# A change to a kernel

A Trainium2 kernel in raw Bass. Each change is traced through the code before it is run; then its result is given, and at the end why.

## The inputs

From the reference program:

~~~python
D_MODEL = 1024
BATCH = 1
SEQ = 512
DEPTH = 1
D_MIX = D_MODEL
D_LRU = D_MIX // 2
D_CONV = D_MIX - D_LRU
LRU_HEADS = 8
LRU_HEAD_DIM = D_LRU // LRU_HEADS
LRU_CONV_WIDTH = 4
LRU_C = 8.0
LRU_A_MIN = 0.9
LRU_A_MAX = 0.999
CONV_GROUPS = 8
CONV_GROUP_DIM = D_CONV // CONV_GROUPS
CONF_KERNEL = 31
PEER_HEADS = 8
PEER_N_KEYS = 128
PEER_N_EXPERTS = PEER_N_KEYS ** 2
PEER_D_QUERY = 256
PEER_HALF = PEER_D_QUERY // 2
PEER_TOPK = 16
PEER_BLOCK = 128
EPS = 1e-6
DEPTH_2 = 2
N_A_LAYERS = (DEPTH_2 + 1) // 2
N_B_LAYERS = DEPTH_2 - N_A_LAYERS
HEAD_DIM = 64
N_HEADS = D_MODEL // HEAD_DIM
N_KV = 4
GQA_R = N_HEADS // N_KV
KV_DIM = N_KV * HEAD_DIM
NUM_BUCKETS = 32
MAX_DISTANCE = 2048
CMP_BLOCK = 32
CMP_STRIDE = 16
CMP_HIDDEN = 256
SEL_BLOCK = 64
SEL_TOPN = 8
SEL_Q_CHUNK = 16
FORCE_BONUS = 100.0
WIN = 256
BAND_BLOCK = 128
DILATIONS = ((128, 1), (512, 4), (2048, 16))
N_DIL = len(DILATIONS)
FFN_HIDDEN = -(-8 * D_MODEL // (3 * 256)) * 256
RMS_EPS = 1e-6
def setup_inputs(seed=0):
    out = dict(first_inputs(seed))
    for name, value in second_inputs(seed + 1).items():
        if name != "x":
            out[name + "_2"] = value
    return out
def setup_inputs(seed=0):
    import zlib
    import numpy as np
    out = dict(_drawn_inputs(seed))
    spreads = {}
    factors = {'lru_b_rg': 6.112,
     'lru_b_ig': 5.395,
     'beta_lru': 2.999,
     'beta_conv': 2.772,
     'a_b_gate_2': 3.275,
     'a_pe_k_2': 8.0,
     'kv_norm_2': 4.103}
    for name, (base, spread) in spreads.items():
        noise = np.random.default_rng([zlib.crc32(name.encode()), seed]).standard_normal(out[name].shape)
        drawn = base * np.exp(spread * noise) if base else spread * noise
        out[name] = __import__('jax').numpy.asarray(drawn.astype(out[name].dtype))
    for name, factor in factors.items():
        out[name] = (out[name] * factor).astype(out[name].dtype)
    return out
~~~

## The kernel

This version passes the check below. Parts that the changes do not touch are left out, as marked.

~~~python
from contextlib import ExitStack
import numpy as np
import concourse.bass as bass
from concourse import mybir
P = 128
ALU = mybir.AluOpType
ACT = mybir.ActivationFunctionType
F32 = mybir.dt.float32
F32R = mybir.dt.float32r
I32 = mybir.dt.int32
U32 = mybir.dt.uint32
AX_X = mybir.AxisListType.X
T = 512
TT = T // P
D = 1024
DK = D // P
# ... lines 17 to 27 left out
NCMP = (T - 32) // 16 + 1
# ... lines 29 to 55 left out
RING = 4
STREAM = (("w_in", 16, DK), ("w_out", 8, DK), ("w_q", 32, DK), ("a_in", 40, DK), ("a_out", 8, DK),
          ("a_up", 44, DK), ("a_down", 16, 11), ("kv", 12, DK), ("b_q", 24, DK), ("b_out", 8, DK),
          ("b_up", 44, DK), ("b_down", 16, 11))
FIRST_UNIT, FIRST_TILE = {}, {}
_u = _o = 0
for _name, _n, _k in STREAM:
    FIRST_UNIT[_name], FIRST_TILE[_name] = _u, _o
    _u += _n
    _o += _n // 2 if _k == 11 else _n
ARENA = 32000
PAIR = 2
GROUPS = TOPK // PAIR
EARLY_PAIRS, ALL_PAIRS = 4, 7
EARLY_GROUPS, LATE_GROUPS = 68, 176
IN_ORDER = (8, 9, 10, 11, 14, 15, 18, 19, 12, 13, 16, 17) + tuple(range(8))
IN_UNITS = len(IN_ORDER)
DIAGS = 4
POOL_TAPS = (15, 15, 12, 4)
PRODS = 4
# ... lines 76 to 83 stand in the diff
    def __init__(self, eng, sem):
        self.eng, self.sem, self.base, self.k = eng, sem, 0, 0
    def do(self, ins):
        ins.then_inc(self.sem, 1)
        self.k += 1
    def settle(self, apart=None):
        self.eng.wait_ge(self.sem, self.base + self.k)
        if apart:
            apart(self.eng)
    def loop(self, start, end, per):
        return StepLoop(self, start, end, per)
class StepLoop:
    def __init__(self, steps, start, end, per):
        self.s, self.start, self.end, self.per = steps, start, end, per
    def __enter__(self):
        self.before = self.s.base, self.s.k
        self.fori = self.s.eng.Fori(self.start, self.end)
# ... lines 101 to 107 left out
def program(nc, t):
    with ExitStack() as ctx:
# ... lines 110 to 113 left out
        ps = ctx.enter_context(nc.psum_tensor("ps", [P, 8, 512], F32))
# ... lines 115 to 118 left out
        sq = sb("sq", [P, DK, T])
        rstd = sb("rstd", [P, T])
        std = sb("std", [P, T])
        ring = sb("ring", [P, RING, 11 * P])
# ... lines 123 to 130 left out
        arena_at = nc.sbuf_base
# ... lines 132 to 154 left out
        class Pieces:
            def __init__(self, parts):
                self.parts = parts
            def __getitem__(self, at):
                _, x, cols = at
# ... lines 160 to 162 left out
        def bank(b):
            return ps[:, b, :]
# ... lines 165 to 188 left out
        last = ring[:, :, :].rearrange("p a b -> p (a b)")[:, 0:4 * D].rearrange("p (s d) -> p s d", s=2)
# ... lines 190 to 212 left out
        after = a.at
# ... lines 214 to 218 left out
        early = Region(20 * T)
        in_early = [early.take(T - P) for _ in range(15)]
        in_early += [Region(ARENA - (T - P)).take(T - P)] + [ring[:, j, D:D + T - P] for j in range(RING)]
        assert e.at <= ARENA - (T - P)
        wide = Region(early.at)
        w1 = wide.take(2, CMP_POS // 2, 256)
        cin = wide.take(2, CMP_POS // 2, NKV * NCMP)
        a2 = Region(after)
        pA, ptA = a2.take(3, 2 * 928), a2.take(2, 16 * P)
        mxA, denA, invA = a2.take(3, 2, 3), a2.take(3, 2, 3), a2.take(3, 2, 3)
        onehot, rowbuf = low[:, 3, :], skT.rearrange("p a b -> p (a b)")
        tables = Region(ARENA - 4 * 896)
        assert max(a2.at, wide.at) <= tables.at
        tabA = tables.take(2, 2, 896)
        attn = sq
        f = Region()
        scaled, silu, gated = f.take(2, T), f.take(2, T), f.take(2, T)
        sums_f = arena[:, 0:3 * T].rearrange("p (a b) -> p a b", a=3)
        sums_a = sq[:, 2:6, :]
        def rounded(name, at, *shape):
# ... lines 239 to 244 stand in the diff
        w_hi, w_lo = rounded("w_hi", at[2], 2, 11 * P), rounded("w_lo", at[3], 2, 11 * P)
        b = Region()
        qB, kvB, vtokB = b.take(24, T), b.take(12, T), b.take(3, TT, 256)
        ptB = b.take(2, 20 * P)
        pB = Pieces([b.take(2 * 1280), b.take(2 * 1280), kvB.rearrange("p a b -> p (a b)")[:, 6 * T:6 * T + 2 * 1280]])
        mxB, denB, invB = b.take(3, 2, 4), b.take(3, 2), b.take(3, 2)
        tabB = n[:, :, :].rearrange("p a b -> p (a b)").rearrange("p (x y d) -> p x y d", x=2, y=2)
        tabB0 = [x[:, :].rearrange("p (y d) -> p y d", y=2) for x in (std, rstd)]
        x_in = [sem(f"x_in{j}") for j in range(TT)]
        vec_in, const_in, gw_in, onehot_in, rel_in = (sem(x) for x in (
            "vec_in", "const_in", "gw_in", "onehot_in", "rel_in"))
        mix_ready, row_squared, row_added = sem("mix_ready"), sem("row_squared"), sem("row_added")
        prod_ready, pool_added, asq_ready, ix_ready, gelu_ready = (sem(x) for x in (
            "prod_ready", "pool_added", "asq_ready", "ix_ready", "gelu_ready"))
        y_squared, conv_added, yb_ready, lru_added, yl_ready = (sem(x) for x in (
            "y_squared", "conv_added", "yb_ready", "lru_added", "yl_ready"))
        out_added, ffn_ready, tok_scaled = sem("out_added"), sem("ffn_ready"), sem("tok_scaled")
        half_done = sem("half_done")
        w_landed = [sem(f"w_landed{j}") for j in range(RING)]
        unit_done = sem("unit_done")
        tile_drained = sem("tile_drained")
        split_hi, split_lo = sem("split_hi"), sem("split_lo")
        n_split_hi, n_split_lo = sem("n_split_hi"), sem("n_split_lo")
# ... lines 268 to 284 left out
        def wait_tile(eng, o):
            eng.wait_ge(tile_drained, o - 3)
        def apart(dve):
            dve.tensor_copy(held[:, 0:1], held[:, 1:2])
        block = ctx.enter_context(nc.Block())
        hs = [h[:, k, :] for k in range(DK)]
        ns = [n[:, k, :] for k in range(DK)]
        def stream(pe, name, rhs):
            _, units, kt = next(s for s in STREAM if s[0] == name)
            u0, o0 = FIRST_UNIT[name], FIRST_TILE[name]
            def body(i, first=False):
                for j in range(RING):
                    if not first:
                        wait_tile(pe, o0 + RING * i + j)
                    pe.wait_ge(w_landed[j], 16 * (u0 // RING + 1 + i))
                    for k in range(kt):
                        mm = pe.matmul(bank(j), ring[:, j, k * P:(k + 1) * P], rhs[k], start=k == 0, stop=k == kt - 1)
                    mm.then_inc(unit_done, 1)
            if u0 == 0:
                body(0, first=True)
            with pe.Fori(1 if u0 == 0 else 0, units // RING) as i:
# ... lines 306 to 312 stand in the diff
            _, units, kt = next(s for s in STREAM if s[0] == name)
            with pool.Fori(0, units // RING) as i:
                for j in range(RING):
                    pool.wait_ge(split_hi, split_units[name] + RING * i + j + 1)
                    pool.tensor_tensor(w_lo[:, j % 2, 0:kt * P], ring[:, j, 0:kt * P], w_hi[:, j % 2, 0:kt * P],
                                       ALU.subtract).then_inc(split_lo, 1)
        def act_stage(act, name, feed=(), first=None, drain=None, unroll=False):
            _, units, kt = next(s for s in STREAM if s[0] == name)
            u0, rounds = FIRST_UNIT[name], units // RING
            def hi(i, no):
                j = no % RING
                act.wait_ge(w_landed[j], 16 * (u0 // RING + 1 + i + no // RING))
                act.wait_ge(unit_done, u0 + RING * i + no - 1)
                act.copy(w_hi[:, j % 2, 0:kt * P], ring[:, j, 0:kt * P]).then_inc(split_hi, 1)
            def body(i, drain, last=False):
                for j in range(RING):
                    if not last or j + 2 < RING:
# ... lines 330 to 338 left out
            body(0, first)
# ... lines 340 to 346 left out
        GAIN = {x: vec[:, VEC[x + "_g"]:VEC[x + "_g"] + DK] for x in ("a_ffn", "kv", "b_mix", "b_ffn")}
        SQUARES = {"a_mix": 0, "a_ffn": 17, "kv": 25, "b_ffn": 33, "fin2": 41}
        ADDS = {"a_mix": 0, "a_ffn": 15, "kv": 22, "b_ffn": 29, "fin2": 36}
        MEANS = {"mix": 1, "conv": 2, "lru": 3, "tok": 4, "a_mix": 5, "a_ffn": 7, "kv": 8, "b_ffn": 9, "fin2": 10}
        def split_high(act, name, k):
            act.activation(n_hi[:, k, :], hs[k], ACT.Copy, scale=GAIN[name][:, k:k + 1]).then_inc(n_split_hi, 1)
        def split_low(dve, name, k):
            dve.wait_ge(n_split_hi, split_tiles[name] + k + 1)
            dve.scalar_tensor_tensor(out=n_lo[:, k, :], in0=hs[k], scalar=GAIN[name][:, k:k + 1], in1=n_hi[:, k, :],
                                     op0=ALU.mult, op1=ALU.subtract).then_inc(n_split_lo, 1)
# ... lines 357 to 362 left out
            if k >= 2:
                dve.wait_ge(square_added, ADDS[name] + k - 1)
            dve.tensor_tensor(sums_f[:, 0, :], sums_f[:, 0, :], sums_f[:, 1 + k % 2, :], ALU.add).then_inc(square_added, 1)
        def sum_mean(pe, name):
            pe.wait_ge(square_added, ADDS[name] + DK - 1)
            pe.matmul(bank(4), ones_d, sums_f[:, 0, :], start=True, stop=True).then_inc(mean_done, 1)
        def take_root(act, name):
            act.wait_ge(mean_done, MEANS[name])
            act.activation(std[:, :], bank(4), ACT.Sqrt, bias=eps).then_inc(root_done, 1)
        def take_rstd(dve, step, name):
            dve.wait_ge(root_done, MEANS[name])
            step.do(dve.reciprocal(rstd[:, :], std[:, :]))
            step.settle()
        def feed_from(act, name, source):
            ready = residual_ready(act, source)
            def tiles(ks):
                for k in ks:
# ... lines 380 to 386 stand in the diff
            if two and j % 2 == 0:
                pe.wait_ge(tile_drained, o0 + 2 * i + j // 2 - 1)
            elif not two:
                wait_tile(pe, o0 + RING * i + j)
            pe.wait_ge(split_lo, c0 + RING * i + j + 1)
            passes = [(k, w, r) for k in range(kt) for w, r in ((w_hi, hi), (w_hi, lo), (w_lo, hi))]
            if first:
                passes = ([(k, w, hi) for k in range(kt) for w in (w_hi, w_lo)] + [(k, w_hi, lo) for k in range(kt)])
            for no, (k, w, r) in enumerate(passes):
                x, cols = k + kt * (j % 2) if two else k, slice(k * P, (k + 1) * P)
                if first and w is w_hi:
                    pe.wait_ge(n_split_hi if r is hi else n_split_lo, split_tiles[first] + k + 1)
                mm = pe.matmul(bank(j // 2 if two else j), w[:, j % 2, cols], r[:, x, :],
                               start=no == 0 and not (two and j % 2),
                               stop=no == len(passes) - 1 and not (two and not j % 2))
                if read and no % 3 == 2 and k < kt - 1:
                    mm.then_inc(read, 1)
            mm.then_inc(unit_done, 1)
        def stream_split(pe, name, hi, lo, start=0, end=None):
            _, units, kt = next(s for s in STREAM if s[0] == name)
# ... lines 407 to 412 stand in the diff
            kt = next(s for s in STREAM if s[0] == name)[2]
            per, tiles = (2, 2) if kt == 11 else (1, RING)
            for k in ks:
                unit_full(dve, name, k // tiles, per * (k % tiles) + per - 1)
                dve.tensor_tensor(hs[k], bank(k % tiles), hs[k], ALU.add).then_inc(tile_drained, 1)
        def residual_ready(eng, name):
            return lambda k: eng.wait_ge(tile_drained, FIRST_TILE[name] + k + 1)
        def group_std(c):
            return sq[:, LK + c, :]
        def centered(c):
            return bank(4 if c < 3 else 6)
        def group_var(c):
            return bank(5 if c < 3 else 7)
        def conv_part(c):
            return sq[:, LK + c, :]
        pool_ops, prod_used = [0], []
        for c in range(LK):
            prod_used += [pool_ops[-1] + (x // 2 if x < 4 else x - 2) + 1 for x in range(POOL_TAPS[c])]
            pool_ops.append(pool_ops[-1] + POOL_TAPS[c] - 1)
        first_prod = [sum(POOL_TAPS[:c]) for c in range(LK)]
# ... lines 433 to 449 left out
        AU, AO = FIRST_UNIT["a_in"], FIRST_TILE["a_in"]
        QU, QO = FIRST_UNIT["w_q"], FIRST_TILE["w_q"]
# ... lines 452 to 482 left out
        EARLY = P * (TT - 1)
        def gate_logits(pe, tt, ks):
            for k in ks:
                mm = pe.matmul(ps[:, 7, 48 * tt:48 * tt + 48], h[:, k, P * tt:P * tt + P], wg[:, k, :],
                               start=k == 0, stop=k == DK - 1)
            return mm
        def peer_pe(pe):
            def first_query(u):
# ... lines 491 to 493 left out
                pe.wait_ge(w_landed[u % RING], 16 * ((QU + u) // RING + 1))
                for k in range(DK):
                    if u == 0:
                        pe.wait_ge(ffn_ready, k + 1)
                    mm = pe.matmul(ps[:, 2 + hd % 2, P * x:P * x + P], ring[:, u % RING, k * P:(k + 1) * P], n[:, k, 0:P],
                                   start=k == 0, stop=k == DK - 1)
                mm.then_inc(unit_done, 1)
            def first_scores(hd):
# ... lines 502 to 506 left out
                for x in range(2):
                    mm = pe.matmul(ps[:, 4 + hd % 2, P * x:P * x + P], q_first[:, 2 * hd + x, :], skT[:, 2 * hd + x, :],
                                   start=True, stop=True)
                mm.then_inc(scores_full, 1)
            def rest_query(u, k):
                if k == 0:
                    pe.wait_ge(tile_drained, REST_O + u - 1)
                    pe.wait_ge(w_landed[u % RING], 16 * ((REST_U + u) // RING + 1))
                mm = pe.matmul(ps[:, 2 + u % 2, 0:T - P], ring[:, u % RING, k * P:(k + 1) * P], n[:, k, P:T],
                               start=k == 0, stop=k == DK - 1)
                if k == DK - 1:
                    mm.then_inc(unit_done, 1)
            def rest_scores(hd):
                pe.wait_ge(tile_drained, REST_O + 2 * hd + 2)
                pe.wait_ge(scores_drained, PH + 2 * hd)
                for tiles in ((1, 2), (3,)):
                    for tt in tiles:
                        for x in range(2):
                            at = 256 * (tt - tiles[0]) + P * x
                            mm = pe.matmul(ps[:, 4 + tt // 3, at:at + P], qT[:, (2 * hd + x) % 4, P * (tt - 1):P * tt],
                                           skT[:, 2 * hd + x, :], start=True, stop=True)
                    mm.then_inc(scores_full, 1)
# ... lines 529 to 536 left out
            def token_means():
                pe.wait_ge(row_added, 2 * DK - 2)
                for tt in range(TT):
                    mm = pe.matmul(ps[:, 1, tt:tt + 1], sq[:, 0, P * tt:P * tt + P], ones_d[:, 0:1], start=True, stop=True)
                mm.then_inc(mean_done, 1)
# ... lines 542 to 553 left out
            def weighted_rows(no):
# ... lines 555 to 560 left out
                for r in range(PAIR):
                    for q in range(2):
                        mm = pe.matmul(bank(2 * (tt % 2) + q), diag[:, no % DIAGS, r, :],
                                       uvrow[p][r][:, D + 512 * q:D + 512 * q + 512],
                                       start=slot + r == 0, stop=slot + r == SLOTS - 1)
                mm.then_inc(uv_used, 1)
# ... lines 567 to 584 left out
            def early_in(p, k):
                if k == 0:
                    pe.wait_ge(tile_drained, AO + p - 1)
                    pe.wait_ge(w_landed[p % RING], 16 * ((AU + p) // RING + 1))
                if p == 0:
                    pe.wait_ge(in_ready, k + 1)
                mm = pe.matmul(ps[:, p % 2, 0:EARLY], ring[:, p % RING, k * P:(k + 1) * P], n[:, k, 0:EARLY],
                               start=k == 0, stop=k == DK - 1)
                if k == DK - 1:
                    mm.then_inc(unit_done, 1)
# ... lines 595 to 639 left out
        def peer_act(act):
# ... lines 641 to 653 left out
            def keep_first_query(hd):
                act.wait_ge(unit_done, QU + 2 * hd + 2)
                act.copy(q_first[:, 2 * hd:2 * hd + 2, :].rearrange("p a b -> p (a b)"),
                         ps[:, 2 + hd % 2, 0:2 * P]).then_inc(tile_drained, 2)
            def keep_first_scores(hd):
                act.wait_ge(scores_full, hd + 1)
                act.copy(s_all[:, 0, 256 * hd:256 * hd + 256], ps[:, 4 + hd % 2, 0:256]).then_inc(scores_drained, 1)
            def keep_rest_query(u):
                act.wait_ge(unit_done, REST_U + u + 1)
                act.wait_ge(scores_full, PH + 2 * max(0, u // 2 - 1))
                act.copy(qT[:, u % 4, 0:T - P], ps[:, 2 + u % 2, 0:T - P]).then_inc(tile_drained, 1)
            def keep_rest_scores(hd):
                act.wait_ge(scores_full, PH + 2 * hd + 1)
                act.copy(s_all[:, 1:3, 256 * hd:256 * hd + 256],
                         bank(4).rearrange("p (a b) -> p a b", a=2)).then_inc(scores_drained, 1)
                act.wait_ge(scores_full, PH + 2 * hd + 2)
                act.copy(s_all[:, 3, 256 * hd:256 * hd + 256], ps[:, 5, 0:256]).then_inc(scores_drained, 1)
            def keep_tokens():
                for q in range(2 * TT):
                    act.wait_ge(tok_turned, q + 1)
                    act.copy(ntok[:, q // 2, 512 * (q % 2):512 * (q % 2) + 512], bank(6 + q % 2)).then_inc(tok_copied, 1)
# ... lines 675 to 705 left out
            def keep_sum(tt):
                for q in range(2):
# ... lines 708 to 710 left out
                    act.copy(acc[q], bank(2 * (tt % 2) + q)).then_inc(acc_ready, 1)
# ... lines 712 to 716 left out
            def keep_early_in(p):
                act.wait_ge(unit_done, AU + p + 1)
                act.copy(in_early[p], ps[:, p % 2, 0:EARLY]).then_inc(tile_drained, 1)
# ... lines 720 to 744 left out
        def retrieve(dve, step, tt, i):
# ... lines 746 to 780 left out
            dve.tensor_scalar(ex, bestv, bestv[:, 0:1], None, ALU.subtract).then_inc(ex_ready, 1)
# ... lines 782 to 810 left out
        def dot_products(dve, no):
            (tt, _), p = place_of(no), pair_of(no)
# ... lines 813 to 827 left out
        def peer_dve(dve, step):
            dve.wait_ge(root_done, MEANS["tok"])
            dve.reciprocal(tok_scale[:, :], tok_std[:, :]).then_inc(tok_scaled, 1)
            for i in range(2):
                for _ in retrieve(dve, step, 0, i):
# ... lines 833 to 883 left out
        def swiglu_pe(pe, l):
            x = "ab".index(l)
            for j in range(RING):
                split_unit(pe, f"{l}_up", 0, j, n_hi, n_lo, first=None if j else f"{l}_ffn")
# ... lines 888 to 890 left out
            pe.wait_ge(tile_drained, FIRST_TILE[f"{l}_up"] + 2 * FK)
            pe.wait_ge(hid_ready, FK * (x + 1))
            stream_split(pe, f"{l}_down", hid_hi, hid_lo)
        def swiglu_act(act, l):
            o0 = FIRST_TILE[f"{l}_up"]
            def silus(i, j):
                if j % 2 == 0:
                    act.wait_ge(tile_drained, o0 + 4 * i + j + 1)
                    act.activation(silu[:, j // 2, :], scaled[:, j // 2, :], ACT.Silu).then_inc(silu_ready[l], 1)
            act_stage(act, f"{l}_up", feed_from(act, f"{l}_ffn", f"{l}_out"), silus, silus)
            if l == "a":
                act_stage(act, "a_down")
                return
            def last_norm(i, j):
                if j % 2:
                    k = 2 * i + j // 2
                    residual_ready(act, "b_down")(k)
                    take_square(act, "fin2", k)
                    act.activation(ns[k], hs[k], ACT.Copy, scale=col("fin2_g", k)).then_inc(fin_ready, 1)
            act_stage(act, "b_down", first=last_norm, drain=last_norm, unroll=True)
# ... lines 911 to 916 stand in the diff
                    add_square(dve, f"{l}_ffn", k - 1)
            split_low(dve, f"{l}_ffn", 0)
            add_square(dve, f"{l}_ffn", DK - 1)
            for k in range(1, DK):
                split_low(dve, f"{l}_ffn", k)
            take_rstd(dve, step, f"{l}_ffn")
            with dve.Fori(0, FK // 2) as i:
                for pr in range(2):
                    no = 2 * i + pr + 1
                    unit_full(dve, f"{l}_up", i, 2 * pr)
                    dve.tensor_tensor(scaled[:, pr, :], bank(2 * pr), rstd[:, :], ALU.mult).then_inc(tile_drained, 1)
                    unit_full(dve, f"{l}_up", i, 2 * pr + 1)
                    dve.tensor_tensor(gated[:, pr, :], bank(2 * pr + 1), rstd[:, :], ALU.mult).then_inc(tile_drained, 1)
                    dve.wait_ge(silu_ready[l], no)
                    dve.wait_ge(tile_drained, FIRST_TILE[f"{l}_up"] + 4 * i + 2 * pr + 2)
                    dve.tensor_tensor(gated[:, pr, :], gated[:, pr, :], silu[:, pr, :], ALU.mult).then_inc(gated_ready, 1)
                    hi, lo = (y[:, bass.ds(2 * i + pr, 1), :].rearrange("p a t -> p (a t)") for y in (hid_hi, hid_lo))
                    dve.wait_ge(gated_ready, FK * x + no)
                    dve.tensor_copy(hi, gated[:, pr, :]).then_inc(hid_hi_ready, 1)
# ... lines 936 to 941 stand in the diff
            pass
        LA, LB = Layer(), Layer()
        LA.name, LB.name = "a", "b"
        LA.p, LA.pt, LA.mx, LA.den, LA.inv = pA, ptA, mxA, denA, invA
        LB.p, LB.pt, LB.mx, LB.den, LB.inv = pB, ptB, mxB, denB, invB
        for L in (LA, LB):
            (L.scores_ready, L.bank_read, L.max_ready, L.exp_done, L.inv_ready, L.scaled, L.scaled_rest, L.turned,
             L.pt_copied, L.last_copied, L.pv_done, L.o_drained) = (sem(f"{x}_{L.name}") for x in (
                 "scores_ready", "bank_read", "max_ready", "exp_done", "inv_ready", "scaled", "scaled_rest", "turned",
                 "pt_copied", "last_copied", "pv_done", "o_drained"))
            L.tab_in = [sem(f"tab_in_{L.name}{x}") for x in range(2)]
        LA.tab_dmas, LB.tab_dmas = 2, 3
        STEPS = 8 * TT
        PER = 6
        def heads(it):
            gp, r = divmod(it, GR)
            return [(2 * gp + half) * GR + r for half in range(2)]
        class Branch:
# ... lines 960 to 964 left out
        def branches(L, s, half):
# ... lines 966 to 970 left out
            if L is LA:
# ... lines 972 to 997 left out
        def turn_list(L, s):
            sides = [branches(L, s, half) for half in range(2)]
            if L is LA:
# ... lines 1001 to 1004 left out
        def turn_chunks(L, s):
            order, full = turn_list(L, s)
            if L is LB:
# ... lines 1008 to 1010 left out
        def chunk_no(L, s):
            return sum(len(turn_chunks(L, x)) for x in range(s))
        def act_chunks(L, s):
            return sum(len(turn_chunks(L, x)) - (L is LA) for x in range(s))
        def chunk_copied(eng, L, s, c):
            if L is LA and c == len(turn_chunks(L, s)) - 1:
# ... lines 1017 to 1019 left out
        def attn_pe(pe, L):
# ... lines 1021 to 1029 left out
            def turn(s):
                for c, chunk in enumerate(turn_chunks(L, s)):
# ... lines 1032 to 1035 left out
                    other = max(half for half, _ in chunk)
# ... lines 1037 to 1039 left out
                    for x, (_, (at, width, _)) in enumerate(chunk):
                        tr = pe.transpose(ps[0:width, 4 + no % 2, P * x:P * x + P], L.p[:, s % 3, at:at + width], ident)
                    tr.then_inc(L.turned, 1)
            def values(s):
# ... lines 1044 to 1046 left out
                if qt == 0 and L is LA and it >= 2:
                    pe.wait_ge(L.o_drained, it - 1)
                if qt == 0 and L is LB and it:
                    pe.wait_ge(L.o_drained, it)
                order, _ = turn_list(L, s)
                sides = [[(x, b) for x, (half, b) in enumerate(order) if half == side] for side in range(2)]
                for y in range(len(sides[0])):
                    for half in range(2):
                        x, (_, width, v) = sides[half][y]
                        mm = pe.matmul(ps[64 * half:64 * half + 64, out_bank(L, it), P * qt:P * qt + P], v,
                                       L.pt[0:width, s % 2, P * x:P * x + P], start=y == 0, stop=y == len(sides[0]) - 1)
                mm.then_inc(L.pv_done, 1)
# ... lines 1059 to 1066 left out
        def out_bank(L, it):
            return 6 + it % 2 if L is LA else 6
        def copy_chunk(copy, L, s, c, done):
            chunk = turn_chunks(L, s)[c]
            full = sum(width == P for _, (_, width, _) in chunk)
            src, dst = bank(4 + (chunk_no(L, s) + c) % 2), L.pt[:, s % 2, 512 * c:512 * c + P * len(chunk)]
            if full:
                ins = copy(dst[:, 0:P * full], src[:, 0:P * full])
            if full < len(chunk):
                w = chunk[-1][1][1]
                ins = copy(dst[0:w, P * full:P * len(chunk)], src[0:w, P * full:P * len(chunk)])
            ins.then_inc(done, 1)
        def attn_dve(dve, step, L):
            A = L is LA
# ... lines 1081 to 1120 left out
            def scale(s):
# ... lines 1122 to 1128 left out
                else:
                    pr = L.p[:, s % 3, 0:sum(b.width for b in sides[0].values())]
# ... lines 1131 to 1143 left out
        def attn_act(act, L):
            A = L is LA
            def exponentials(s):
# ... lines 1147 to 1151 left out
                for half in range(2):
                    if not A:
                        n_all = sum(b.width for b in sides[half].values())
# ... lines 1155 to 1164 left out
            def copies(s):
                if s >= 2:
                    act.wait_ge(L.pv_done, s - 1)
                for c in range(len(turn_chunks(L, s)) - A):
                    act.wait_ge(L.turned, chunk_no(L, s) + c + 1)
                    copy_chunk(act.copy, L, s, c, L.pt_copied)
            def drain(it):
                act.wait_ge(L.pv_done, TT * (it + 1))
                act.copy(attn[:, it, :].rearrange("p (a t) -> p a t", a=TT),
                         bank(out_bank(L, it)).rearrange("p (a t) -> p a t", a=TT)[:, :, ::-1]).then_inc(L.o_drained, 1)
# ... lines 1175 to 1181 left out
        def attn_pool(pool, L):
            for s in range(STEPS):
                pool.wait_ge(L.inv_ready, s + 1)
                side = branches(L, s, 1)
                if L is LA:
# ... lines 1187 to 1193 left out
        def attn_tables(sp, L):
# ... lines 1195 to 1197 left out
            for it in range(8):
# ... lines 1199 to 1201 left out
                if L is LA:
# ... lines 1203 to 1213 left out
        def turn_values(pe, src, first, groups, turned, copied, banks=(6, 7)):
            for q in range(2 * groups):
# ... lines 1216 to 1218 left out
                for j in range(4):
                    tt, gp = 2 * tp + j // 2, j % 2
                    tr = pe.transpose(ps[:, banks[q % 2], P * j:P * j + P], src[:, first[x] + gp, P * tt:P * tt + P], ident)
                tr.then_inc(turned, 1)
        def copy_values(dve, dst, groups, turned, copied, banks=(6, 7)):
            for q in range(2 * groups):
                x, tp = divmod(q, 2)
                dve.wait_ge(turned, q + 1)
                dve.tensor_copy(dst[:, x, 2 * tp:2 * tp + 2, :], bank(banks[q % 2])).then_inc(copied, 1)
        def drain_unit(dve, name, dst, i, j, scale=None):
            unit_full(dve, name, i, j)
            to = dst[:, bass.ds(RING * i + j, 1), :]
            if scale is None:
                dve.tensor_tensor(to.rearrange("p o t -> p (o t)"), bank(j), rstd[:, :], ALU.mult).then_inc(tile_drained, 1)
            else:
                src, by = (x.rearrange("p (a t) -> p a t", a=TT)[:, :, ::-1] for x in (bank(j), rstd[:, :]))
# ... lines 1235 to 1246 left out
        def layer_a_pe(pe):
# ... lines 1248 to 1251 left out
            for p in range(IN_UNITS):
                pe.wait_ge(w_landed[p % RING], 16 * ((AU + IN_UNITS + p) // RING + 1))
                for k in range(DK):
                    mm = pe.matmul(last_columns(p), ring[:, p % RING, k * P:(k + 1) * P], n[:, k, EARLY:T],
                                   start=k == 0, stop=k == DK - 1)
                mm.then_inc(unit_done, 1)
                if p == 5:
                    pe.wait_ge(square_added, ADDS["a_ffn"])
                    for x in range(2):
                        pe.matmul(bank(4 + x), ones_d, sums_a[:, x, :], start=True, stop=True).then_inc(mean_done, 1)
# ... lines 1262 to 1266 left out
            for kv in range(2):
                pe.wait_ge(cin_ready, kv + 1)
                for tile in range(2):
                    for p in range(CMP_POS // 2):
                        mm = pe.matmul(hidden(kv, tile), w1[:, kv, p, P * tile:P * tile + P],
                                       cin[:, kv, p, :], start=p == 0,
                                       stop=p == CMP_POS // 2 - 1)
                    mm.then_inc(hc_ready, 1)
            pe.wait_ge(tile_drained, AO + IN_UNITS + 12)
            turn_values(pe, proj, (14, 18), 2, vt_turned, vt_copied, (1, 2))
            pe.wait_ge(gl_biased, 1)
            pe.wait_ge(w2_in, 16)
            pe.wait_ge(hg_ready, 4)
            for half in range(2):
                for tile in range(2):
                    pe.matmul(ps[64 * half:64 * half + 64, 4, 0:62], w2[:, 0, tile, :], hg[:, 0, tile, half, :],
                              start=tile == 0, stop=tile == 1)
            for g in range(NKV):
                u, half = divmod(g, 2)
                for tile in range(2):
                    mm = pe.matmul(ps[0:NCMP, 5, 64 * g:64 * g + 64], hg[:, 1, tile, half, NCMP * u:NCMP * u + NCMP],
                                   w2[:, 1, tile, :], start=tile == 0, stop=tile == 1)
            mm.then_inc(cmp_ready, 1)
            pe.wait_ge(gate_ready, 1)
            pe.wait_ge(vt_copied, 4)
            pe.matmul(ps[:, 7, 0:TT * 48], flip, gateA.rearrange("p a b -> p (a b)"), start=True,
                      stop=True).then_inc(gate_flipped, 1)
            pe.wait_ge(cmp_copied, 2)
# ... lines 1295 to 1301 stand in the diff
            act.activation(sums_a[:, 2:4, :].rearrange("p a b -> p (a b)").rearrange("p (k t) -> p k t", k=DK),
                           h[:, :, EARLY:T], ACT.Square).then_inc(square_ready, 1)
            act.wait_ge(mean_done, MEANS["a_mix"])
            act.activation(std[:, :], bank(4), ACT.Sqrt, bias=eps).then_inc(root_done, 1)
            act.wait_ge(ratio_ready, 1)
            act.activation(std[:, :], sums_a[:, 3, :], ACT.Sqrt, bias=eps).then_inc(root_done, 1)
            act.wait_ge(gl_biased, 1)
            act.activation(gateA, gateA, ACT.Sigmoid).then_inc(gate_ready, 1)
            act.wait_ge(tile_drained, AO + IN_UNITS + 10)
            for kv in range(2):
                for tile in range(2):
                    act.wait_ge(hc_ready, 2 * kv + 2)
                    act.activation(hg[:, kv, tile].rearrange("p a b -> p (a b)"), hidden(kv, tile),
                                   ACT.Gelu_apprx_tanh).then_inc(hg_ready, 1)
            act.wait_ge(cmp_ready, 1)
            act.copy(kcmp, ps[:, 4, 0:62]).then_inc(cmp_copied, 1)
            act.copy(vcmp[0:NCMP, :], ps[0:NCMP, 5, 0:256]).then_inc(cmp_copied, 1)
            attn_act(act, LA)
        def layer_a_dve(dve, step):
            dve.wait_ge(peer_added, 2 * TT)
            dve.tensor_tensor(n[:, :, EARLY:T], h[:, :, EARLY:T], spread(in_gain[:, :], P), ALU.mult).then_inc(in_ready, 1)
            dve.wait_ge(square_ready, SQUARES["a_ffn"])
# ... lines 1324 to 1336 left out
            dve.tensor_tensor(ratio, ratio, bank(5), ALU.mult).then_inc(ratio_ready, 1)
# ... lines 1338 to 1344 left out
            def drain_in(p):
                u = IN_ORDER[p]
                for cols, src in ((slice(0, EARLY), in_early[p]), (slice(EARLY, T), last_columns(p))):
                    to, by = proj[:, u, cols], rstd[:, cols]
                    if src is not in_early[p]:
                        dve.wait_ge(unit_done, AU + IN_UNITS + 4 * (p // 4) + 4)
# ... lines 1351 to 1390 left out
            attn_dve(dve, step, LA)
        def layer_a_pool(pool):
            pool.wait_ge(uv_used, ALL_GROUPS)
            pool.dma_start(w1, t["w1"]).then_inc(w1_in, 16)
            attn_pool(pool, LA)
        def layer_a_sp(sp):
# ... lines 1397 to 1399 left out
                              ap=[[CMP_LEN, 16], [ROWLEN, NH], [1, CMP_COLS]])
                sp.dma_start(tcmp[16 * x:16 * x + 16, :, :], src).then_inc(tcmp_in, 16)
            sp.wait_ge(tile_drained, AO + 2 * IN_UNITS)
            attn_tables(sp, LA)
        def layer_b_pe(pe):
            for j in range(RING):
                split_unit(pe, "kv", 0, j, n_hi, n_lo, first=None if j else "kv")
                if j == 0:
                    sum_mean(pe, "kv")
            stream_split(pe, "kv", n_hi, n_lo, start=1, end=2)
            for j in range(RING):
                split_unit(pe, "kv", 2, j, n_hi, n_lo, read=kv_read if j == RING - 1 else None)
            for j in range(RING):
                split_unit(pe, "b_q", 0, j, n_hi, n_lo, first=None if j else "b_mix")
            pe.wait_ge(tile_drained, FIRST_TILE["kv"] + 12)
            turn_values(pe, kvB, (6, 8, 10), 3, vt_turned_b, vt_copied_b)
            stream_split(pe, "b_q", n_hi, n_lo, start=1)
            pe.wait_ge(tile_drained, FIRST_TILE["b_q"] + 24)
# ... lines 1418 to 1424 stand in the diff
                for k in range(DK):
                    if k < DK - 1:
                        act.wait_ge(kv_read, k + 1)
                    else:
                        act.wait_ge(unit_done, FIRST_UNIT["kv"] + 12)
                    split_high(act, "b_mix", k)
            act_stage(act, "b_q", (lambda: None, second_gain, lambda: None))
            attn_act(act, LB)
        def layer_b_dve(dve, step):
            add_residual(dve, "a_down", range(DK - 1))
            for k in range(DK - 1):
                split_low(dve, "kv", k)
                if k:
                    add_square(dve, "kv", k)
            add_residual(dve, "a_down", [DK - 1])
            split_low(dve, "kv", DK - 1)
            add_square(dve, "kv", DK - 1)
# ... lines 1442 to 1445 left out
            for k in range(DK):
                split_low(dve, "b_mix", k)
            drain_unit(dve, "kv", kvB, 2, RING - 1)
            for j in range(RING):
                drain_unit(dve, "b_q", qB, 0, j, -DH ** -0.5)
            copy_values(dve, vtokB, 3, vt_turned_b, vt_copied_b)
            drain_units(dve, "b_q", qB, 1, 6, -DH ** -0.5)
            attn_dve(dve, step, LB)
        def layer_b_pool(pool):
            split_rests(pool, "kv")
            split_rests(pool, "b_q")
            pool.wait_ge(tile_drained, FIRST_TILE["b_q"] + 24)
            attn_pool(pool, LB)
        def layer_b_sp(sp):
            sp.wait_ge(tile_drained, FIRST_TILE["b_down"] - 2 * FK - DK)
            attn_tables(sp, LB)
        @block.sync
        def _(sp):
            def load_x(k):
                sp.dma_start(h[:, 2 * k:2 * k + 2, :], t["x"][:, 2 * k:2 * k + 2, :]).then_inc(x_in[k], 16)
            for name, units, kt in STREAM:
                u0 = FIRST_UNIT[name]
                if name == "a_out":
                    layer_a_sp(sp)
                if name == "b_out":
# ... lines 1471 to 1481 left out
                def load(i, j, first, past=0):
                    if not first:
                        sp.wait_ge(unit_done, u0 + past + RING * i + j - RING + 1)
                    sp.dma_start(ring[:, j, 0:kt * P],
                                 t[name][bass.ds(RING * i + j, 1)].rearrange("u p c -> p (u c)")).then_inc(w_landed[j], 16)
                if u0 == 0:
# ... lines 1488 to 1507 left out
                with sp.Fori(1 if u0 == 0 else 0, units // RING) as i:
# ... lines 1509 to 1515 left out
        def _(pe):
            def project(u):
                if u >= RING:
                    wait_tile(pe, u)
                pe.wait_ge(w_landed[u % RING], 16 * (u // RING + 1))
                for k in range(DK):
                    if u == 0:
                        pe.wait_ge(mix_ready, k + 1)
                    mm = pe.matmul(bank(u % RING), ring[:, u % RING, k * P:(k + 1) * P], ns[k], start=k == 0, stop=k == DK - 1)
                mm.then_inc(unit_done, 1)
# ... lines 1526 to 1535 left out
            def lru_gates():
                pe.wait_ge(gw_in, 32)
                pe.wait_ge(cn_ready, 2)
                for c in range(LK):
                    pe.wait_ge(xc_ready, c + 1)
                    for g in range(4):
                        if 4 * c + g >= 2:
                            pe.wait_ge(gates_read, 4 * c + g - 1)
                        pe.matmul(bank(4 + g % 2), gw[:, 4 * g + c, :], xc[:, c, :], start=True,
# ... lines 1545 to 1548 left out
            pe.matmul(bank(4), ones_d, sq[:, 0, :], start=True, stop=True).then_inc(mean_done, 1)
# ... lines 1550 to 1570 left out
            def out_half(u, x):
                if x == 0 and u < RING:
                    wait_tile(pe, FIRST_TILE["w_out"] + u)
                pe.wait_ge(w_landed[u // 2], 16 * (FIRST_UNIT["w_out"] // RING + 1 + x))
                for k in range(LK):
# ... lines 1576 to 1578 left out
                    mm = pe.matmul(bank(u), ring[:, u // 2, at:at + P], (cacc, gelug)[x][:, k, :],
                                   start=x == 0 and k == 0, stop=x == 1 and k == LK - 1)
                if x:
                    mm.then_inc(unit_done, 1)
                elif u % 2:
                    mm.then_inc(half_done, 1)
            for u in range(DK - 1):
# ... lines 1586 to 1590 left out
                if u == 2:
                    pe.wait_ge(conv_added, LK - 1)
                    pe.matmul(bank(5), ones_l, sq[:, 0, :], start=True, stop=True).then_inc(mean_done, 1)
            pe.wait_ge(lru_added, LK - 1)
            pe.matmul(bank(7), ones_l, sq[:, LK, :], start=True, stop=True).then_inc(mean_done, 1)
# ... lines 1596 to 1606 left out
        def _(act):
# ... lines 1608 to 1617 left out
            act.activation(std[:, :], bank(4), ACT.Sqrt, bias=eps).then_inc(root_done, 1)
# ... lines 1619 to 1646 left out
            def keep_gates(c):
                for g in range(4):
                    act.wait_ge(gates_ready, 4 * c + g + 1)
                    dst, bias = (igate, "b_ig") if g % 2 else (rgate, "b_rg")
                    act.activation(dst[:, g // 2, c, :], bank(4 + g % 2), ACT.Sigmoid,
# ... lines 1652 to 1707 left out
            act.activation(std[:, :], bank(5), ACT.Sqrt, bias=eps).then_inc(root_done, 1)
# ... lines 1709 to 1712 left out
            act.activation(lru_std, bank(7), ACT.Sqrt, bias=eps).then_inc(root_done, 1)
# ... lines 1714 to 1722 left out
        def _(dve):
# ... lines 1724 to 1753 left out
            def drain(u, dst):
                dve.wait_ge(unit_done, u + 1)
                dve.tensor_tensor(dst, bank(u % RING), rstd[:, :], ALU.mult).then_inc(tile_drained, 1)
# ... lines 1757 to 1762 left out
            def conv_taps(c, between={}):
                dve.wait_ge(glu_ready, c + 1)
                part, marks = [bank(6), bank(7)], []
# ... lines 1766 to 1819 left out
            step.do(dve.tensor_scalar(lamw[:, 4, :], lamw[:, 2, :], 1.0, None, ALU.subtract))
# ... lines 1821 to 1893 left out
            for k in range(DK):
                dve.wait_ge(unit_done, FIRST_UNIT["w_out"] + k + 1)
                dve.tensor_tensor(out_scaled[:, k % 2, :], bank(k), rstd[:, :], ALU.mult).then_inc(tile_drained, 1)
                dve.wait_ge(tile_drained, FIRST_TILE["w_out"] + k + 1)
# ... lines 1898 to 1906 left out
            for k in range(DK):
                add_residual(dve, "b_down", [k])
# ... lines 1909 to 1916 left out
        def _(pool):
# ... lines 1918 to 1922 left out
            def conv_adds(c):
# ... lines 1924 to 1927 left out
                for x in range(0, 4, 2):
                    first, second = prod(x), prod(x + 1)
                    pool.tensor_tensor((a, b)[x // 2], first, second, ALU.add).then_inc(pool_added, 1)
# ... lines 1931 to 1993 left out
def layout(i):
# ... lines 1995 to 2013 left out
    return {
# ... lines 2015 to 2030 left out
        "a_out": units(paired(g["a_w_out_2"][0], 0)),
        "a_up": units(g["ffn_w_up_2"][0], up), "a_down": down(g["ffn_w_down_2"][0]),
        "kv": units(kvw), "b_q": units(bq), "b_out": units(paired(g["b_w_out_2"][0], 0)),
        "b_up": units(g["ffn_w_up_2"][1], up), "b_down": down(g["ffn_w_down_2"][1]),
# ... lines 2035 to 2048 left out
~~~

## The check

Each version is built for the chip and then run in the instruction-level simulator with its race detector on. The run must end, and the outputs must be finite and agree with the reference within bounds. A version can fail by a data race, a semaphore race, a deadlock, NaN or inf, wrong values, a read of memory that it has not written, or a refusal by the build. The simulator fills memory that was never written with NaN and refuses most reads of bytes that still belong to an earlier tile.

## Change 1, to the kernel above

~~~diff
--- before.py
+++ after.py
@@ -76,8 +76,9 @@
 HALF_ROWS = 2048
 NROWCHUNK = -(-ROWLEN // 512)
 NCONST = 6 * P + TOPK + 1
-SPLIT = (("a_up", "a_ffn"), ("a_down", None), ("kv", "kv"), ("b_q", "b_mix"),
-         ("b_up", "b_ffn"), ("b_down", None))
+SPLIT = (("a_out", "a_o"), ("a_up", "a_ffn"), ("a_down", None), ("kv", "kv"), ("b_q", "b_mix"),
+         ("b_out", "b_o"), ("b_up", "b_ffn"), ("b_down", None))
+WHOLE_FIRST = ("a_out", "b_out")
 def spread(ap, n):
     return ap.unsqueeze(len(ap.shape)).broadcast_to(list(ap.shape) + [n])
 class Steps:
@@ -239,6 +240,7 @@
             assert at % 32 == 0
             return nc.alloc_sbuf_tensor_at(name, [P, *shape], F32R, offset=at)
         n_hi, n_lo = rounded("n_hi", n_at, DK, T), rounded("n_lo", sq_at, DK, T)
+        o_hi, o_lo = (rounded(x, arena_at + 4 * (3 + y) * T, DK, T) for x, y in (("o_hi", 0), ("o_lo", DK)))
         at = [arena_at + 4 * f.at + 4 * x for x in (0, FK * T)] + [arena_at + 4 * (ARENA - 11 * P * x) for x in (4, 2)]
         assert f.at + 2 * FK * T <= ARENA - 4 * 11 * P and a.at <= ARENA - 4 * 11 * P
         hid_hi, hid_lo = rounded("hid_hi", at[0], FK, T), rounded("hid_lo", at[1], FK, T)
@@ -306,7 +308,7 @@
                 body(i)
         split_units, split_tiles = {}, {}
         for name, norm in SPLIT:
-            split_units[name] = sum(u for x, u, _ in STREAM if x in split_units)
+            split_units[name] = sum(u - (x in WHOLE_FIRST) for x, u, _ in STREAM if x in split_units) - (name in WHOLE_FIRST)
             if norm:
                 split_tiles[norm] = DK * len(split_tiles)
         def split_rests(pool, name):
@@ -380,7 +382,20 @@
                     ready(k)
                     split_high(act, name, k)
                     take_square(act, name, k)
-            return (lambda: tiles(range(DK - 1)), lambda: tiles([DK - 1]), lambda: take_root(act, name))
+            def early():
+                if source not in WHOLE_FIRST:
+                    tiles(range(DK - 1))
+                    return
+                out_high(act, source, 1)
+                for k in range(DK):
+                    if k == 2:
+                        out_high(act, source, 2)
+                    act.copy(o_hi[:, k, :], attn[:, k, :]).then_inc(n_split_hi, 1)
+                for u in range(3, DK):
+                    out_high(act, source, u)
+                    tiles([u - 3])
+                tiles(range(DK - 3, DK - 1))
+            return (early, lambda: tiles([DK - 1]), lambda: take_root(act, name))
         def split_unit(pe, name, i, j, hi, lo, first=None, read=None):
             _, units, kt = next(s for s in STREAM if s[0] == name)
             o0, c0, two = FIRST_TILE[name], split_units[name], kt == 11
@@ -407,6 +422,30 @@
             with pe.Fori(start, units // RING if end is None else end) as i:
                 for j in range(RING):
                     split_unit(pe, name, i, j, hi, lo)
+        def out_project(pe, name, norm):
+            u0 = FIRST_UNIT[name]
+            wait_tile(pe, FIRST_TILE[name])
+            pe.wait_ge(w_landed[0], 16 * (u0 // RING + 1))
+            for k in range(DK):
+                mm = pe.matmul(bank(0), ring[:, 0, k * P:(k + 1) * P], attn[:, k, :], start=k == 0, stop=k == DK - 1)
+            mm.then_inc(unit_done, 1)
+            for u in range(1, DK):
+                split_unit(pe, name, u // RING, u % RING, o_hi, o_lo, first=norm if u == 1 else None)
+        def out_high(act, name, u):
+            u0, j = FIRST_UNIT[name], u % RING
+            act.wait_ge(w_landed[j], 16 * ((u0 + u) // RING + 1))
+            if u >= 3:
+                act.wait_ge(unit_done, u0 + u - 1)
+            act.copy(w_hi[:, u % 2, 0:DK * P], ring[:, j, 0:DK * P]).then_inc(split_hi, 1)
+        def out_rests(pool, name):
+            for u in range(1, DK):
+                pool.wait_ge(split_hi, split_units[name] + u + 1)
+                pool.tensor_tensor(w_lo[:, u % 2, 0:DK * P], ring[:, u % RING, 0:DK * P], w_hi[:, u % 2, 0:DK * P],
+                                   ALU.subtract).then_inc(split_lo, 1)
+        def out_lows(dve, norm):
+            for k in range(DK):
+                dve.wait_ge(n_split_hi, split_tiles[norm] + k + 1)
+                dve.tensor_tensor(o_lo[:, k, :], attn[:, k, :], o_hi[:, k, :], ALU.subtract).then_inc(n_split_lo, 1)
         def unit_full(eng, name, i, j):
             eng.wait_ge(unit_done, FIRST_UNIT[name] + RING * i + j + 1)
         def add_residual(dve, name, ks=range(DK)):
@@ -911,6 +950,7 @@
             take_root(act, "fin2")
         def swiglu_dve(dve, step, l):
             x = "ab".index(l)
+            out_lows(dve, f"{l}_o")
             for k in range(DK):
                 add_residual(dve, f"{l}_out", [k])
                 if k >= 2:
@@ -936,6 +976,7 @@
                     dve.wait_ge(hid_hi_ready, FK * x + no)
                     dve.tensor_tensor(lo, gated[:, pr, :], hi, ALU.subtract).then_inc(hid_ready, 1)
         def swiglu_pool(pool, l):
+            out_rests(pool, f"{l}_out")
             split_rests(pool, f"{l}_up")
             split_rests(pool, f"{l}_down")
         class Layer:
@@ -1295,7 +1336,7 @@
             pe.wait_ge(tile_drained, AO + 2 * IN_UNITS)
             attn_pe(pe, LA)
             pe.wait_ge(LA.o_drained, 8)
-            stream(pe, "a_out", [attn[:, k, :] for k in range(DK)])
+            out_project(pe, "a_out", "a_o")
         def layer_a_act(act):
             act.wait_ge(square_added, 2 * DK - 2)
             act.wait_ge(peer_added, 2 * TT)
@@ -1418,7 +1459,7 @@
             pe.wait_ge(vt_copied_b, 6)
             attn_pe(pe, LB)
             pe.wait_ge(LB.o_drained, 8)
-            stream(pe, "b_out", [attn[:, k, :] for k in range(DK)])
+            out_project(pe, "b_out", "b_o")
         def layer_b_act(act):
             act_stage(act, "kv", feed_from(act, "kv", "a_down"))
             def second_gain():
~~~

### Trace

1. Hunks in order.
 - `SPLIT` gains `a_out`/`a_o` and `b_out`/`b_o`, and `WHOLE_FIRST` is new.
 - `o_hi` and `o_lo` are F32R tensors laid over the arena.
 - `split_units` subtracts one unit per whole-first stream.
 - `feed_from` gets `early()`, which adds ACT copies into `w_hi` and `o_hi` (`split_hi`, `n_split_hi`).
 - `out_project` (PE, banks 0 to 3), `out_high` (ACT), `out_rests` (Pool, `w_lo`, `split_lo`) and `out_lows` (DVE, `o_lo`, `n_split_lo`) are new.
 - `swiglu_dve` and `swiglu_pool` call `out_lows` and `out_rests` first.
 - Both layers replace `stream` by `out_project`.

2. Unit counts. `split_units["a_out"]` is -1. Then `a_up` 8-1=7, `a_down` 51, `kv` 67, `b_q` 79, `b_out` 103-1=102, `b_up` 110, `b_down` 154. For `a_out`, `u`=1 waits for -1+0+1+1=1 and `u`=7 for 7. For `b_out`, `u`=1 waits for 104, one past the 103 units split earlier. `out_rests` uses `split_units[name] + u + 1`, the same numbers. The counts agree.

3. Tile counts. `split_tiles`: `a_o` 0, `a_ffn` 8, `kv` 16, `b_mix` 24, `b_o` 32, `b_ffn` 40. ACT adds 8 to `n_split_hi` per name in this order, and DVE adds 8 to `n_split_lo`. These agree too.

4. Space. `o_hi` covers arena columns 1536 to 5632 and `o_lo` 5632 to 9728. `sums_f` ends at 1536, so `take_square` does not touch `o_hi`. `silu[:, 1]`, `gated` and `hid_hi` overlap it. Are they written too early? They are written only after up units are full, and PE issues those after all eight out units, with matmuls completing in program order. Closed by `unit_full(dve, f"{l}_up", i, 2 * pr)`.

5. What lay there before: attention operands, in B `qB` from column 0. ACT starts `early()` after `attn_act`, whose last drain has `act.wait_ge(L.pv_done, TT * (it + 1))`, 32 at `it`=7. The last value matmul follows the scores, tables, scaling and transposes. `w_hi` starts at column 26368 and `w_lo` at 29184, among others over `tabA` in A and over the end of `ptB` and `pB` in B; the same wait covers them, and Pool reaches `w_lo` only through `split_hi`.

6. Reuse of `w_hi`. `out_high` for `u`=3 waits `u0 + 2`, so units 0 and 1 are done and slot 1 is free. `u`=7 waits `u0 + 6`, units 0 to 5. A finished unit implies its `split_lo`, hence Pool's reads of ring and `w_hi`. Ring reloads wait on `unit_done`, so they follow those reads too. `u`=1 and 2 have long-free slots.

7. Deadlock? DVE runs `out_lows`, then residual `k`, then from `k`=2 the square of `k-1`. At `k`=2 it needs square 1; ACT gives it after `out_high(4)`, which needs units 0 to 2 done, and DVE has just seen unit 2. At `k`=5 it needs square 4, after `out_high(7)`, which needs unit 5, already seen. At `k`=7 it needs square 6, given by the last `tiles`. PE unit 4 waits tile `o0 + 1`, unit 7 `o0 + 4`. No cycle is visible. The order of `feed[0]` against `hi(0, 0)` is in left-out lines; `hi(0, 0)` first would deadlock, since it needs unit 6. The printed `second_gain` use suggests feed parts interleaved with `hi`, but it does not show which comes first.

8. Operands. `w_hi`/`w_lo` with `o_hi`/`o_lo` are F32R pairs, written by ACT, DVE and Pool as F32R outputs. Unit 0 uses F32 `ring` and `attn` as before. `split_unit` with `first="a_o"` waits per `k` for both hi and lo tiles; later units follow on PE. Banks are `j`, drained under `wait_tile`. `n_lo` overlays `sq`, that is `attn`: `split_low(dve, ..., 0)` comes after residual 7, so every `attn` reader is finished.

9. Who writes `attn`, and does each new reader wait? `drain(it)` is an ACT copy into `attn[:, it, :]` with `.then_inc(L.o_drained, 1)`. The old reader, PE, had `pe.wait_ge(L.o_drained, 8)` and still has it. The new reader on ACT is `act.copy(o_hi[:, k, :], attn[:, k, :])`. Question: what orders it after the ACT write of the same bytes?

10. Between them ACT issues `out_high(1)`, copies and `out_high(2)`. Their waits are `w_landed[1]` and `w_landed[2]`; neither has a `unit_done` wait because `u` < 3. Weight loads are gated by freed ring slots on the printed lines, not by `o_drained`. The first wait that depends on PE's out units, `out_high(3)`, stands after all eight `o_hi` copies.

11. Indirect paths. In layer A, PE waits `o_drained >= it - 1` before `values` of `it`; at `it`=7 that is 6, drains 0 to 5. ACT's `pv_done` wait of 32 inherits that, so `attn[:, 0:6]` is ordered. Drains 6 and 7 are not. In layer B, PE waits `it`, so drains 0 to 6 are ordered and drain 7 is not. `k`=7 is read with no completion wait in both layers.

12. Does one queue suffice? ACT is strict FIFO for issue, and the Trainium skill's VectorE page warns that a same-engine read after write without a semaphore can be stale, naming a ScalarE accumulator case too, and that the compiler treats it as needing a semaphore. It also says one intervening DVE op removed the effect there; for ScalarE copies at a distance it does not say. Intervening copies make a stale value unlikely, but they are not a semaphore edge.

13. The kernel itself shows self-waits even where other ops intervene: `dve.wait_ge(square_added, ADDS[name] + k - 1)` before an add into `sums_f[:, 0, :]`, `dve.wait_ge(hid_hi_ready, FK * x + no)`, and `Steps.settle`. The new code has none on `o_drained`. A wait at the end of `attn_act` (left-out lines 1175 to 1181) would close it; it is not printed.

14. DVE's `out_lows` waits `n_split_hi`, raised by an ACT copy later than the drains, and later completion covers earlier ACT writes. That read is ordered. The ACT read remains open.

15. Weighing. Counts, aliases, slots and the printed wait chain close. The unclosed access is ACT's copy of `attn[:, 7, :]` (and 6 in layer A) after ACT's own drain, with no wait on `o_drained`. Values would likely come out right, so the race detector is the expected first complaint, in layer A. What leaves room for a pass is a left-out wait or a detector that accepts ACT queue order.

Verdict before the run: it fails with a data race (chance of passing: 42 in 100).

### Result

The version failed with a data race.

~~~text
RaceCondition: Single-core race (core 0)
READ(sq) without proper synchronization with prior op WRITE(sq) which is Activation instruction #835, but this READ is only synchronized with Activation instructions through #834.
Prior Instruction I-10141 : ACT TensorCopy wait:S[pv_done_a]>=32 out=[dt.float32@sq_set+3584:[[4096, 128], [1, 512]]] in=[dt.float32@ps_set+3711:[[4096, 128], [128, 4], [-1, 128]]]  update:S[o_drained_a]++1
Current Instruction I-10153 : ACT TensorCopy out=[dt.float32r@o_hi_51_set+3584:[[4096, 128], [1, 512]]] in=[dt.float32@sq_set+3584:[[4096, 128], [1, 512]]]  update:S[n_split_hi]++1
~~~

## Trying a fix

Steps 9 to 11 and 15 found it: ACT's drain of `attn[:, 7, :]` (#835, I-10141, `sq` offset 3584 = 7 × 512) is unordered before I-10153, the `k`=7 copy into `o_hi`. ACT needs its own `o_drained` wait at 8; `early()` serves both layers.

~~~diff
--- before.py
+++ after.py
@@ -387,4 +387,5 @@
                     tiles(range(DK - 1))
                     return
+                act.wait_ge((LA if source == "a_out" else LB).o_drained, 8)
                 out_high(act, source, 1)
                 for k in range(DK):
~~~

Each drain raises `o_drained` once, so a count of 8 completes all eight before any `o_hi` copy, in either layer; `out_lows` inherits that order through `n_split_hi`. The drains precede the wait and need nothing from `early()`, so it adds no cycle. `LA` and `LB` are bound before the engine bodies run. What remains is the unprinted order of `feed[0]` and `hi(0, 0)`, which could still deadlock, and later reuse that the first race hid. Chance of passing: 84 in 100.

The patched version passed the check.

The pass confirms that this wait cures the race reported in layer A and that no race or deadlock is reported in either layer; the patched version was not run on a chip. It adds more order than needed: `out_high(1)`, which does not read `attn`, and the early tiles' copies wait for all eight drains. By the message, which has the read synchronized up to the instruction before tile 7's drain, a wait for 8 just before the copy at `k` = 7 would order the reported pair. Layer B's arm was not tested alone.

## Why change 1 failed

Issue order on ACT is not accepted as synchronization for a same-engine read after a write; the check's race rule asks for a wait or an explicit drain that covers the write. Before the change `attn` was multiplied on PE behind `pe.wait_ge(LA.o_drained, 8)`, which does not hold ACT. Whether a chip would return stale data is unclear: the Trainium skill's VectorE page measured stale same-engine reads, but one intervening DVE op removed them, and here several ACT copies intervene.

The trace in hindsight. The trace's forecast of a data race in layer A was right. Steps 9 and 10 decided it by finding the ACT read that no wait orders, and step 11 by naming tile 7 in both layers.

Steps 11 and 15 are wrong about tile 6 in layer A: its drain precedes tile 7's on ACT, and the message has the read synchronized up to the instruction before tile 7's drain. The read at `k`=6 comes before the reported one and was not reported.

Step 13 lists `hid_hi_ready` among waits "where other ops intervene". In the printed lines `dve.tensor_copy(hi, gated[:, pr, :])` raises it and the wait follows directly, with no op between. The one printed call of `settle`, in `take_rstd`, also follows its `reciprocal` directly. The failing run also settles that step's possible hidden wait: none covered tile 7's drain.

Step 7's doubt about `feed[0]` and `hi(0, 0)` rested on left-out lines; the patched version ran to its end without a deadlock.

To carry over. When a change adds a reader of a buffer on the engine that wrote it, check that a wait or an explicit drain covers the write before the read, directly or through a chain of waits. Issue order alone is not accepted, and the wait that served the old reader on another engine covers the new one only if the new reader in turn waits on something that engine does afterwards.
